# A change to a kernel

A Trainium2 kernel in Tile for eight cores. Each change is traced through the code before it is run; then its result is given, and at the end why.

## The inputs

From the reference program:

~~~python
D_MODEL = 2048
BATCH = 1
SEQ = 256
DEPTH = 2
HEAD_DIM = 128
N_ATTN_HEADS = D_MODEL // (2 * HEAD_DIM)
N_CONV_GROUPS = D_MODEL // (2 * HEAD_DIM)
D_ATTN = N_ATTN_HEADS * HEAD_DIM
D_CONV = N_CONV_GROUPS * HEAD_DIM
D_MIX = D_ATTN + D_CONV
D_IN = 3 * D_ATTN + 3 * D_CONV
SPLIT_POINTS = (D_ATTN, 2 * D_ATTN, 3 * D_ATTN, 3 * D_ATTN + D_CONV, 3 * D_ATTN + 2 * D_CONV)
D_FF = 4 * D_MODEL
CONV_WIDTH = 3
DILATED_CONFIGS = ((128, 1), (512, 4), (2048, 16))
BAND_BLOCK = 128
ROPE_THETA = 10000.0
DEEPNORM_ALPHA = (2 * DEPTH) ** 0.25
DEEPNORM_BETA = (8 * DEPTH) ** -0.25
MOD_SCALE = 0.1
LN_EPS = 1e-5
RMS_EPS = 1e-6
NEG_INF = -1e30
kernel_name = "hymba_dilated_attn_shortconv_deepnorm_adaln"
_drawn_inputs = setup_float32
def setup_float32(seed: int = 0) -> dict:
    key = jax.random.key(0)
    ks = jax.random.split(key, 16)
    f32 = jnp.float32
    col_scale = jnp.ones((D_IN,), f32).at[2 * D_ATTN:3 * D_ATTN].set(DEEPNORM_BETA)
    return {
        "x": jax.random.normal(ks[0], (BATCH, SEQ, D_MODEL), f32),
        "c": jax.random.normal(ks[1], (BATCH, D_MODEL), f32),
        "w_in": jax.random.normal(ks[2], (DEPTH, D_MODEL, D_IN), f32) * (D_MODEL ** -0.5) * col_scale,
        "conv_w": jax.random.normal(ks[3], (DEPTH, CONV_WIDTH, D_CONV), f32) * (CONV_WIDTH ** -0.5),
        "mix_norm_g": 1.0 + 0.02 * jax.random.normal(ks[4], (DEPTH, D_MIX), f32),
        "w_out": jax.random.normal(ks[5], (DEPTH, D_MIX, D_MODEL), f32) * (D_MIX ** -0.5) * DEEPNORM_BETA,
        "w_mod": jax.random.normal(ks[6], (DEPTH, D_MODEL, 6 * D_MODEL), f32) * (D_MODEL ** -0.5) * MOD_SCALE,
        "b_mod": 0.01 * jax.random.normal(ks[7], (DEPTH, 6 * D_MODEL), f32),
        "ln1_g": 1.0 + 0.02 * jax.random.normal(ks[8], (DEPTH, D_MODEL), f32),
        "ln1_b": 0.01 * jax.random.normal(ks[9], (DEPTH, D_MODEL), f32),
        "w_ff1": jax.random.normal(ks[10], (DEPTH, D_MODEL, D_FF), f32) * (D_MODEL ** -0.5) * DEEPNORM_BETA,
        "w_ff2": jax.random.normal(ks[11], (DEPTH, D_FF, D_MODEL), f32) * (D_FF ** -0.5) * DEEPNORM_BETA,
        "ln2_g": 1.0 + 0.02 * jax.random.normal(ks[12], (DEPTH, D_MODEL), f32),
        "ln2_b": 0.01 * jax.random.normal(ks[13], (DEPTH, D_MODEL), f32),
    }
def setup_float32(seed=0):
    import zlib
    import numpy as np
    out = dict(_drawn_inputs(seed))
    spreads = {}
    factors = {'mix_norm_g': 5.493, 'ln1_b': 3.199, 'ln2_b': 3.284}
    for name, (base, spread) in spreads.items():
        noise = np.random.default_rng([zlib.crc32(name.encode()), seed]).standard_normal(out[name].shape)
        drawn = base * np.exp(spread * noise) if base else spread * noise
        out[name] = __import__('jax').numpy.asarray(drawn.astype(out[name].dtype))
    for name, factor in factors.items():
        out[name] = (out[name] * factor).astype(out[name].dtype)
    return out
def setup_inputs():
    return {k: jnp.asarray(v).astype(jnp.bfloat16) for k, v in setup_float32(0).items()}
~~~

## The kernel

This version passes the check below. Parts that the changes do not touch are left out, as marked.

~~~python
import math
import numpy as np
import concourse.bass as bass
from concourse import mybir
BF = mybir.dt.bfloat16
F32 = mybir.dt.float32
ALU = mybir.AluOpType
ACTF = mybir.ActivationFunctionType
ALL8 = ("core_a", "core_b", "hbm")
GROUPS = [list(range(8))]
D = 2048
S = 256
T = 128
L = 2
HD = 128
ALPHA = float((2 * L) ** 0.25)
LN_EPS = 1e-5
RMS_EPS = 1e-6
SCALE = HD ** -0.5
NEG = -1e30
NSLOT = 12
MAXOUT = 4
PW = 2 * (T + 2) + 4
def input_shard_spec():
    return {
        "x": (None, None, ALL8),
        "w_in": (None, None, "core_a"),
        "mix_norm_g": (None, ALL8),
        "w_out": (None, None, ALL8),
        "ln1_g": (None, ALL8),
        "ln1_b": (None, ALL8),
        "w_ff1": (None, None, ALL8),
        "w_ff2": (None, ALL8, None),
    }
# ... lines 35 to 46 left out
    ident = np.eye(128)
# ... lines 48 to 58 left out
def kernel(tc, ins, outs):
# ... lines 60 to 67 left out
    ET = mybir.EngineType
# ... lines 69 to 78 left out
    ):
        st1 = const.tile([20, 256], BF, name="st1")
        st2 = const.tile([16, 256], BF, name="st2")
        tb = const.tile([128, 768], BF, name="tb")
        xt = const.tile([128, 2, 256], BF, name="xt")
        selt = const.tile([128, 4], F32, name="selt")
        gb = const.tile([128, D], BF, name="gb")
        tf = const.tile([128, 384], F32, name="tf")
# ... lines 87 to 100 left out
        ident = tb[:, 0:128]
# ... lines 102 to 105 left out
        am, cm, esc, ebi = (selt[:, i : i + 1] for i in range(4))
        ones = const.tile([128, 128], BF, name="ones")
        nc.vector.memset(ones[:], 1.0)
        zz = const.tile([128, 512], BF, name="zz")
        nc.vector.memset(zz[:], 0.0)
        def warm(n):
            pw = pst.tile([128, 512], F32, name="st")
            for _ in range(n):
                nc.tensor.matmul(pw[:], ones[:], zz[:], start=True, stop=True)
        sgn = const.tile([128, 2], BF, name="sgn")
        nc.vector.memset(sgn[:, 0:1], -1.0 / D)
        nc.vector.memset(sgn[:, 1:2], 1.0 / D)
        epst = const.tile([128, 1], F32, name="epst")
        nc.vector.memset(epst[:], LN_EPS)
        nc.gpsimd.memset(gb[:], 0.0)
        rcp = [const.tile([128, 128], BF, name="rcp%d" % h) for h in range(2)]
        abp = [const.tile([128, 2, 128], BF, name="abp%d" % i) for i in range(3)]
        for a in (*rcp, *abp):
            nc.vector.memset(a[:], 0.0)
        identf = const.tile([128, 128], F32, name="identf")
        nc.vector.tensor_copy(identf[:], ident)
        prm1 = const.tile([128, 2, 20], F32, name="prm1")
        prm2 = const.tile([128, 2, 16], F32, name="prm2")
        def params(stage, prm, n):
            pt0 = pst.tile([128, 2, n], BF, name="st")
            for t in range(2):
                nc.tensor.transpose(pt0[:, t, :], stage[:, t * 128 : (t + 1) * 128], ident[0:n, 0:n])
            nc.vector.tensor_copy(prm[:], pt0[:])
        params(st1, prm1, 20)
        ex = const.tile([128, 2, 8], F32, name="ex")
# ... lines 136 to 138 left out
        cond = const.tile([128, 8, 2], BF, name="cond")
# ... lines 140 to 142 left out
        def lnp(i, l):
            return prm2[:, :, 2 * i + l]
        ubuf, vbuf, mbuf, rbuf = {}, {}, {}, {}
        for h in range(2):
            ubuf[h] = comm.tile([128, 8, PW], BF, name="uall%d" % h)
            mbuf[h] = comm.tile([128, 8, 2 * T], BF, name="mall%d" % h)
            rbuf[h] = comm.tile([128, 8, 2 * T], BF, name="rall%d" % h)
            vbuf[h] = comm.tile([128, 8, PW], BF, name="vall%d" % h)
        abuf = comm.tile([128, 8, 4], BF, name="aball")
# ... lines 152 to 154 left out
        pace = [MAXOUT]
        def stream(dst, src, after=None):
            d = nc.sync.dma_start(out=dst, in_=src)
            if len(chain) >= pace[0]:
                tc.add_manual_dep(d.ins, chain[-pace[0]].ins.name, sync_dep, reason="pace")
            if after is not None:
                tc.add_manual_dep(d.ins, after.ins.name, sync_dep, reason="yield to an exchange")
            chain.append(d)
        def load(src, k, parts=4, after=None):
            w = wp.tile([128, 4096], BF, name="w")
            wv = w[:].rearrange("p (k c) -> p k c", k=k)
            for a in range(0, k, k // parts):
                stream(wv[:, a : a + k // parts], src[:, a : a + k // parts], after if a == 0 else None)
            return wv
        def load_mod(l, v, after=None):
            src = ins["w_mod"][l].rearrange("(k p) (v c) -> p k v c", p=128, v=6)
            return load(src[:, :, v, bass.ds(pid * 256, 256)], 16, after=after)
        def load_in(l, s):
            src = ins["w_in"][l].rearrange("(k p) (s c) -> p k s c", p=128, s=3)
            return load(src[:, :, s, bass.ds((pid % 4) * 256, 256)], 16)
        def load_out(l, after=None):
            return load(ins["w_out"][l].rearrange("(k p) c -> p k c", p=128), 16, after=after)
        def load_ff1(l, j):
            src = ins["w_ff1"][l].rearrange("(k p) c -> p k c", p=128)
            return load(src[:, :, j * 256 : (j + 1) * 256], 16)
        def load_ff2(l, j):
            src = ins["w_ff2"][l].rearrange("(k p) c -> p k c", p=128)
            return load(src[:, :, j * 512 : (j + 1) * 512], 8)
        modt = const.tile([128, L, 6, 2], F32, name="modt")
        def mod_vec(l, v, wv):
            pm = pst.tile([128, 2], F32, name="st")
            for t in range(2):
                for k in range(16):
                    nc.tensor.matmul(
                        pm[:, t : t + 1],
                        wv[:, k, t * 128 : (t + 1) * 128],
                        cond[:, k // 2, k % 2 : k % 2 + 1],
                        start=k == 0,
                        stop=k == 15,
                    )
            m = modt[:, l, v, :]
            b = prm1[:, :, 8 + l * 6 + v]
            if v in (1, 2, 4, 5):
                nc.vector.scalar_tensor_tensor(m, pm[:], 1.0, b, op0=ALU.add, op1=ALU.add)
            else:
                nc.vector.tensor_tensor(m, pm[:], b, op=ALU.add)
        fold = const.tile([128, L, 2, 4, 2], F32, name="fold")
        def fold_vec(l, which, sc, sh):
            g, b = lnp(2 * which, l), lnp(2 * which + 1, l)
            f = fold[:, l, which]
            nc.vector.tensor_tensor(f[:, 0, :], g, sc, op=ALU.mult)
            nc.vector.tensor_tensor(f[:, 1, :], b, sc, op=ALU.mult)
            nc.vector.tensor_tensor(f[:, 1, :], f[:, 1, :], sh, op=ALU.add)
            nc.vector.tensor_scalar(f[:, 2, :], g, ALPHA, None, op0=ALU.mult)
            nc.vector.tensor_scalar(f[:, 3, :], b, ALPHA, None, op0=ALU.mult)
        xres = [const.tile([128, 2, T], F32, name="xres%d" % h) for h in range(2)]
        kT = const.tile([128, 2, S], BF, name="kT")
        vT = const.tile([128, 2, 2, T], BF, name="vT")
        pc = const.tile([128, 2, 2 + S], BF, name="pc")
        nc.vector.memset(pc[:], 0.0)
        wd = const.tile([128, L, 3, 2, 128], BF, name="wd")
        hT = [const.tile([128, 8, T], BF, name="hT%d" % h) for h in range(2)]
        abr = const.tile([128, 4, 256], BF, name="abr")
        def conv_diag(l):
            for i in range(3):
                for g in range(2):
                    nc.scalar.activation(
                        wd[:, l, i, g], ident, ACTF.Identity,
                        scale=prm2[:, g, 10 + 3 * l + i : 11 + 3 * l + i],
                    )
        with tc.collective(replica_groups=GROUPS, shared_outs=shared, sems=20) as cc:
            sems = iter(cc.sems)
            def allgather(dst, src):
                r = next(sems)
                inc = cc.remote_dma_broadcast_einops(
                    dst[:].bitcast(F32), src[:].bitcast(F32), remote_sem=r, repeat="R p f -> S p R f"
                )
                cc.wait_inc(r, inc, acquire=[dst[:]])
            def alltoall(dst, src):
                r = next(sems)
                inc = cc.remote_dma_broadcast_einops(
                    dst[:], src[:], remote_sem=r, rearrange="R p S f -> S p R f"
                )
                cc.wait_inc(r, inc, acquire=[dst[:]])
            def moving(buf, k, n):
                o = (k % 2) * (T + 2)
                return buf[:, k // 2, o : o + n]
            def proj_mm(ps, w, buf, g, n, more):
                for k in range(16):
                    nc.tensor.matmul(
                        ps[:, g, 0:n],
                        w[:, k, g * 128 : (g + 1) * 128],
                        moving(buf, k, n),
                        start=k == 0 and (g == 0 or not more),
                        stop=k == 15 and not more,
                    )
            def ab_copy(ps, s):
                nc.vector.tensor_copy(abp[s % 3][:, :, 0:2], ps[:, :, T : T + 2])
            def ab_rows(s):
                pt = pst.tile([128, 2, 128], BF, name="st")
                for g in range(2):
                    nc.tensor.transpose(pt[:, g, :], abp[s % 3][:, g, :], ident)
                nc.scalar.activation(
                    abr[:, s, :], pt[:].rearrange("p g c -> p (g c)"), ACTF.Identity
                )
            def ab_mm(w, s):
                pa = pst.tile([128, 2, 2], F32, name="st")
                for g in range(2):
                    for k in range(16):
                        nc.tensor.matmul(
                            pa[:, g, :],
                            w[:, k, g * 128 : (g + 1) * 128],
                            abuf[:, k // 2, 2 * (k % 2) : 2 * (k % 2) + 2],
                            start=k == 0,
                            stop=k == 15,
                        )
                nc.vector.tensor_copy(abp[s][:, :, 0:2], pa[:])
            def rank2(ps, s, rows):
                for g in range(2):
                    nc.tensor.matmul(
                        ps[:, g, 0:T],
                        abr[:, s, g * 128 : (g + 1) * 128],
                        rows[:],
                        start=False,
                        stop=g == 1,
                    )
            def rank2_apart(ps, s, rows):
                pc2 = patt.tile([128, 2, T], F32, name="att")
                for g in range(2):
                    nc.tensor.matmul(
                        pc2[:, g], abr[:, s, g * 128 : (g + 1) * 128], rows[:], start=True, stop=True
                    )
                cr = work.tile([128, 2, T], F32, name="cr")
                nc.scalar.activation(cr[:], pc2[:], ACTF.Identity)
                t1 = work.tile([128, 2, T], F32, name="t1")
                nc.vector.tensor_tensor(t1[:], ps[:, :, 0:T], cr[:], op=ALU.add)
                return t1
            def ln_send(ps, gate, f, h, dst, extra=True):
                z = half.tile([128, 2, T], F32, name="z%d" % h)
                zb = half.tile([128, 2, T], BF, name="zb%d" % h)
                zq = half.tile([128, 2, T], BF, name="zq%d" % h)
                for t in range(2):
                    nc.vector.scalar_tensor_tensor(
                        z[:, t, :], ps[:, t, :], gate[:, t : t + 1], xres[h][:, t, :],
                        op0=ALU.mult, op1=ALU.add,
                    )
                    nc.scalar.activation(zq[:, t], z[:, t], ACTF.Square)
                nc.vector.tensor_copy(zb[:], z[:])
                return [None, z, zb, zq, f, extra]
            def ln_scale(st, h):
                _, z, _, _, f, extra = st
                us = half.tile([128, PW], BF, name="us%d" % h)
                uv = us[:, 0 : 2 * T + 4].rearrange("p (t c) -> p t c", t=2)
                for t in range(2):
                    nc.vector.tensor_scalar(
                        uv[:, t, 0:T], z[:, t, :], f[:, 0, t : t + 1], None, op0=ALU.mult
                    )
                if extra:
                    nc.vector.tensor_copy(uv[:, :, T:], f[:, 0:2, :].rearrange("p i t -> p t i"))
                else:
                    nc.vector.memset(uv[:, :, T:], 0.0)
                st[0] = us
            def ln_stats(st, dst):
                us, z, zb, zq, _, _ = st
                pz = pst.tile([128, 2], F32, name="st")
                for i, a in enumerate((zb, zq)):
                    for t in range(2):
                        nc.tensor.matmul(
                            pz[:, i : i + 1], a[:, t, :], sgn[:, i : i + 1], start=t == 0, stop=t == 1
                        )
                ready = nc.vector.tensor_copy(us[:, 2 * T + 4 :].bitcast(F32), pz[:])
                allgather(dst, us)
                return z, ready
            def ln_recv(dst, key):
                s2 = work.tile([128, 2], F32, name="s2")
# ... lines 330 to 335 left out
                var = work.tile([128, 2], F32, name="var")
# ... lines 337 to 344 left out
                cols = half.tile([128, 2], F32, name="cols" + key)
# ... lines 346 to 348 left out
            def ln_rows(rc, key):
                pt = pst.tile([128, T], BF, name="st")
                nc.tensor.transpose(pt[:], rc[:], ident)
                rows = half.tile([128, T], BF, name="rows" + key)
                nc.scalar.activation(rows[:], pt[:], ACTF.Identity)
                return rows
            def ln_bcast(cols, key):
                pb = pst.tile([128, 2, T], F32, name="st")
                for i in range(2):
                    nc.tensor.transpose(
                        pb[:, i, :], cols[:, i : i + 1].broadcast_to([128, 128]), identf[:]
                    )
                bc = half.tile([128, 2, T], F32, name="bc" + key)
                nc.scalar.activation(bc[:], pb[:], ACTF.Identity)
                return bc
            def new_xres(z, bc, f, h):
                rb = bc[:, 0].unsqueeze(1).broadcast_to([128, 2, T])
                nb = bc[:, 1].unsqueeze(1).broadcast_to([128, 2, T])
                nc.gpsimd.tensor_tensor(z[:], z[:], rb, op=ALU.mult)
                nc.gpsimd.tensor_tensor(z[:], z[:], nb, op=ALU.add)
                for t in range(2):
                    nc.gpsimd.tensor_scalar(
                        xres[h][:, t, :], z[:, t, :], f[:, 2, t : t + 1], f[:, 3, t : t + 1],
                        op0=ALU.mult, op1=ALU.add,
                    )
            def attention(l, h, xb):
                cs = cos[:, h * T : (h + 1) * T].unsqueeze(1).broadcast_to([128, 2, T])
                sn = sin[:, h * T : (h + 1) * T].unsqueeze(1).broadcast_to([128, 2, T])
                qr = half.tile([128, 2, T], BF, name="qr%d" % h)
                nb = h + 1
                nk = nb * T
                for s, dst in ((0, qr[:]), (1, kT[:, :, h * T : (h + 1) * T])):
                    t1 = work.tile([128, 2, T], BF, name="t1b")
                    nc.vector.tensor_tensor(t1[:], xb[:, s], cs, op=ALU.mult)
                    t2 = work.tile([128, 2, T], BF, name="t2b")
                    nc.vector.tensor_tensor(t2[:], xb[:, s], sn, op=ALU.mult)
                    yield
                    pr = patt.tile([128, 2, T], F32, name="att")
# ... lines 387 to 391 left out
                for g in range(2):
                    pss = patt.tile([128, nk], F32, name="att")
                    nc.tensor.matmul(pss[:], qr[:, g, :], kT[:, g, 0:nk], start=True, stop=True)
                    sm = work.tile([128, 256], F32, name="sm")
                    mx = work.tile([128, 2], F32, name="mx")
# ... lines 397 to 401 left out
                    p = work.tile([128, 256], BF, name="p")
                    nc.scalar.activation(
                        p[:, 0:nk], sm[:, 0:nk], ACTF.Exp, bias=mx[:, 1:2], scale=SCALE
                    )
                    sc.append(p)
                yield
                pv = patt.tile([128, 2, T], BF, name="att")
                for g in range(2):
                    nc.tensor.transpose(pv[:, g, :], xb[:, 2, g, :], ident)
                nc.vector.tensor_copy(vT[:, :, h, :], pv[:])
                o = 2 + h * T
                nc.vector.tensor_tensor(pc[:, :, o : o + T], xb[:, 1], xb[:, 2], op=ALU.mult)
                yield
                pt = half.tile([128, 2, 2, T], BF, name="pt%d" % h)
                for g in range(2):
                    ppt = patt.tile([128, 2, T], BF, name="att")
                    for b in range(nb):
                        nc.tensor.transpose(ppt[:, b, :], sc[g][:, b * T : (b + 1) * T], ident)
                    nc.vector.tensor_copy(pt[:, g, 0:nb], ppt[:, 0:nb])
                pcv = patt.tile([128, 2, T], F32, name="att")
                for g in range(2):
                    for i in range(3):
                        nc.tensor.matmul(
                            pcv[:, g, :], wd[:, l, i, g], pc[:, g, o - 2 + i : o - 2 + i + T],
                            start=i == 0, stop=i == 2,
                        )
                cv = half.tile([128, 2, T], F32, name="cv%d" % h)
                nc.vector.scalar_tensor_tensor(
                    cv[:], pcv[:], cm, xb[:, 0], op0=ALU.mult, op1=ALU.mult
                )
                yield
                po = [patt.tile([128, T], F32, name="att") for g in range(2)]
                pl = patt.tile([128, 2, T], F32, name="att")
                osel = half.tile([128, 2, T], F32, name="osel%d" % h)
                sq = half.tile([128, 2, T], BF, name="sq%d" % h)
                l2 = half.tile([128, 2, T], BF, name="l2%d" % h)
                for g in range(2):
                    for b in range(nb):
                        nc.tensor.matmul(
                            po[g][:], vT[:, g, b, :], pt[:, g, b, :], start=b == 0, stop=b == nb - 1
                        )
                for b in range(nb):
                    nc.tensor.matmul(pl[:], ones[:], pt[:, :, b, :], start=b == 0, stop=b == nb - 1)
                nc.scalar.activation(l2[:], pl[:], ACTF.Square, scale=esc, bias=ebi)
                for g in range(2):
                    nc.vector.scalar_tensor_tensor(
                        osel[:, g], po[g][:], am, cv[:, g], op0=ALU.mult, op1=ALU.add
                    )
                    nc.scalar.activation(sq[:, g], osel[:, g], ACTF.Square)
                yield
                rr = half.tile([128, 2, T], F32, name="rr%d" % h)
                ms = half.tile([128, 2 * T], BF, name="ms%d" % h)
                for g in range(2):
                    pms = patt.tile([128, T], F32, name="att")
                    nc.tensor.matmul(pms[:], ones[:], sq[:, g], start=True, stop=False)
                    nc.tensor.matmul(pms[:], ones[:], l2[:, g], start=False, stop=True)
                    nc.scalar.activation(rr[:, g], pms[:], ACTF.Ln, scale=1.0 / HD)
                    nc.scalar.activation(rr[:, g], rr[:, g], ACTF.Exp, scale=-0.5)
                    nc.vector.scalar_tensor_tensor(
                        ms[:, g * T : (g + 1) * T], osel[:, g], prm2[:, g, 8 + l : 9 + l], rr[:, g],
                        op0=ALU.mult, op1=ALU.mult,
                    )
                allgather(mbuf[h], ms)
                yield
            pend = {}
            w0, w1_ = load_mod(0, 0), load_mod(0, 1)
            ws = [load_in(0, 0)]
            stream(tb[:, 256:768], b_dram[:, 256:768])
            ws.append(load_in(0, 1))
            stream(tf[:], f_dram[:, :])
            ws.append(load_in(0, 2))
            px = []
            for h in range(2):
                p = patt.tile([128, 2, T], BF, name="att")
# ... lines 476 to 480 left out
            for h in range(2):
                us = half.tile([128, PW], BF, name="us%d" % h)
# ... lines 483 to 488 left out
            for h in range(2):
                us, uv = us0[h]
                for t in range(2):
                    nc.vector.tensor_scalar(
                        uv[:, t, 0:T], px[h][:, t, :],
                        modt[:, 0, 1, t : t + 1], modt[:, 0, 0, t : t + 1],
                        op0=ALU.mult, op1=ALU.add,
                    )
                allgather(ubuf[h], us)
            params(st2, prm2, 16)
            conv_diag(0)
            zin = {}
            bcs = {}
            holds = [None] * 4
            for l in range(L):
                last = l == L - 1
                wm = {v: load_mod(l, v, after=holds[i + 1]) for i, v in enumerate((2, 4, 3))}
                wo = load_out(l)
                pace[0] = 3 if last else MAXOUT
                xb = [half.tile([128, 3, 2, T], BF, name="xb%d" % h) for h in range(2)]
                att = [attention(l, h, xb[h]) for h in range(2)]
                pss = {}
                fin = fold[:, 0, 1]
                def sec_mm(h, s, g):
                    if g == 0:
                        pss[h, s] = pacc.tile([128, 2, T + 2], F32, name="acc")
                    proj_mm(pss[h, s], ws[s], ubuf[h], g, T, l > 0)
                def sec_out(h, s):
                    ps = pss[h, s]
                    if l == 0:
                        nc.scalar.activation(xb[h][:, s], ps[:, :, 0:T], ACTF.Identity)
                    else:
                        rb = bcs[h][:, 0].unsqueeze(1).broadcast_to([128, 2, T])
                        rank2(ps, s, pend[h][0])
                        nc.vector.tensor_tensor(xb[h][:, s], ps[:, :, 0:T], rb, op=ALU.mult)
                def sec(h, s):
                    sec_mm(h, s, 0)
                    sec_mm(h, s, 1)
                    sec_out(h, s)
                def A():
                    next(att[0])
                def B():
                    next(att[1])
                def recv(h):
                    pend[h] = ln_recv(ubuf[h], "u%d" % h)
                def rows(h):
                    pend[h] = (ln_rows(pend[h][0], "u%d" % h), pend[h][1])
                    bcs[h] = ln_bcast(pend[h][1], "u%d" % h)
                def recv(h):
                    pend[h] = ln_recv(ubuf[h], "u%d" % h)
                def rows(h):
                    pend[h] = (ln_rows(pend[h][0], "u%d" % h), pend[h][1])
                    bcs[h] = ln_bcast(pend[h][1], "u%d" % h)
                def M(v):
                    mod_vec(l, v, wm[v])
                def out_mm(h, ps, t):
                    for k in range(16):
                        nc.tensor.matmul(
                            ps[:, t, :],
                            wo[:, k, t * 128 : (t + 1) * 128],
                            mbuf[h][:, k // 2, (k % 2) * T : (k % 2 + 1) * T],
                            start=k == 0,
                            stop=k == 15,
                        )
                if l == 0:
                    sec(0, 0)
                    A()
                    sec(1, 0)
                    A()
                    B()
                    sec(0, 1)
                    A()
                    B()
                    sec_mm(1, 1, 0)
                    A()
                    sec_mm(1, 1, 1)
                    sec_out(1, 1)
                    sec_mm(0, 2, 0)
                    A()
                    B()
                    sec_mm(0, 2, 1)
                    sec_out(0, 2)
                    B()
                    sec_mm(1, 2, 0)
                    A()
                    A()
                    sec_mm(1, 2, 1)
                    A()
                    sec_out(1, 2)
                    B()
                    B()
                    A()
                    M(2)
                    B()
                    B()
                    M(4)
                    B()
                    M(3)
                    warm(5)
                else:
                    recv(0)
                    sec_mm(0, 0, 0)
                    rows(0)
                    sec_mm(0, 0, 1)
                    sec_out(0, 0)
                    A()
                    sec_mm(0, 1, 0)
                    A()
                    sec_mm(0, 1, 1)
                    sec_out(0, 1)
                    A()
                    sec_mm(0, 2, 0)
                    A()
                    sec_mm(0, 2, 1)
                    A()
                    sec_out(0, 2)
                    recv(1)
                    sec_mm(1, 0, 0)
                    A()
                    A()
                    rows(1)
                    sec_mm(1, 0, 1)
                    A()
                    sec_out(1, 0)
                    B()
                    sec_mm(1, 1, 0)
                    A()
                    B()
                    sec_mm(1, 1, 1)
                    sec_out(1, 1)
                    B()
                    new_xres(zin[0], bcs[0], fin, 0)
                    new_xres(zin[1], bcs[1], fin, 1)
                    sec_mm(1, 2, 0)
                    B()
                    sec_mm(1, 2, 1)
                    B()
                    sec_out(1, 2)
                    M(2)
                    B()
                    B()
                    M(4)
                    M(3)
                    B()
                w1 = [load_ff1(l, j) for j in range(4)]
                if last:
                    wm5 = load_mod(l, 5)
                w2 = [load_ff2(l, j) for j in range(3)]
                if not last:
                    wm0 = load_mod(l + 1, 0)
                w2.append(load_ff2(l, 3))
                if not last:
                    wm5 = load_mod(l, 5)
                    wm1 = load_mod(l + 1, 1)
                if not last:
                    wnext = [load_in(l + 1, s) for s in range(3)]
                po = [pacc.tile([128, 2, T], F32, name="acc") for h in range(2)]
                out_mm(0, po[0], 0)
                out_mm(0, po[0], 1)
                if l > 0:
                    B()
                f1 = fold[:, l, 0]
                zf = {}
                st = ln_send(po[0], modt[:, l, 2], f1, 0, vbuf[0])
                fold_vec(l, 0, modt[:, l, 4], modt[:, l, 3])
                ln_scale(st, 0)
                if l > 0:
                    zf[0], _ = ln_stats(st, vbuf[0])
                    warm(4)
                out_mm(1, po[1], 0)
                if l == 0:
                    zf[0], _ = ln_stats(st, vbuf[0])
                out_mm(1, po[1], 1)
                st = ln_send(po[1], modt[:, l, 2], f1, 1, vbuf[1])
                ln_scale(st, 1)
                zf[1], _ = ln_stats(st, vbuf[1])
                if l == 0:
                    nc.gpsimd.dma_start(out=gb[0:1, :], in_=ins["ln2_g"][L - 1 : L, :])
# ... lines 667 to 669 left out
                def f_mm(h, j, g):
                    if g == 0:
                        pf[h, j] = pacc.tile([128, 2, T + 2], F32, name="acc")
                    proj_mm(pf[h, j], w1[j], vbuf[h], g, T + 2 if h == 0 else T, h == 1)
                def f_out(h, j):
                    ps = pf[h, j]
# ... lines 676 to 680 left out
                    r = work.tile([128, 2, T], F32, name="r")
                    rb = bcf[h][:, 0].unsqueeze(1).broadcast_to([128, 2, T])
                    nc.vector.scalar_tensor_tensor(
                        r[:], src[:], 0.0, rb, op0=ALU.max, op1=ALU.mult
                    )
                    nc.scalar.activation(hT[h][:, 2 * j : 2 * j + 2, :], r[:], ACTF.Square)
                def f_recv(h):
                    rws[h] = ln_recv(vbuf[h], "v%d" % h)
                def f_rows(h):
                    rws[h] = (ln_rows(rws[h][0], "v%d" % h), rws[h][1])
                    bcf[h] = ln_bcast(rws[h][1], "v%d" % h)
                warm(4)
                f_recv(0)
                if l == 0:
                    order = [(0, 0), (0, 1), (1, 0), (1, 1), (0, 2), (1, 2), (0, 3), (1, 3)]
                else:
                    order = [(0, 0), (0, 1), (0, 2), (1, 0), (0, 3), (1, 1), (1, 2), (1, 3)]
                b_at = order.index((1, 0))
                for i, (h, j) in enumerate(order):
                    f_mm(h, j, 0)
                    if i == b_at:
                        f_recv(1)
                    if i > 0:
                        ph, pj = order[i - 1]
                        if ph == 0:
                            ab_rows(pj)
                    f_mm(h, j, 1)
                    if h == 0:
# ... lines 709 to 713 left out
                    if i > 0:
                        f_out(*order[i - 1])
                f_out(*order[-1])
                new_xres(zf[0], bcf[0], f1, 0)
                new_xres(zf[1], bcf[1], f1, 1)
                if not last:
                    conv_diag(l + 1)
                fs = [half.tile([128, 8, 2 * T], BF, name="fs%d" % h) for h in range(2)]
                def g_mm(h, j):
                    ps = pacc.tile([128, 4, T], F32, name="acc")
                    for i in range(4):
                        for k in range(8):
                            nc.tensor.matmul(
                                ps[:, i, :],
                                w2[j][:, k, i * 128 : (i + 1) * 128],
                                hT[h][:, k, :],
                                start=k == 0,
                                stop=k == 7,
                            )
                    cp = nc.scalar.activation(
                        fs[h][:, 2 * j : 2 * j + 2, :].rearrange("p s f -> p (s f)"),
                        ps[:].rearrange("p i f -> p (i f)"),
                        ACTF.Identity,
                    )
                    if j == 3:
                        holds[h] = cp
                f2 = fold[:, l, 1]
                def reduce_send(h):
                    ps = pacc.tile([128, 2, T], F32, name="acc")
                    for r in range(8):
                        nc.tensor.matmul(
                            ps[:].rearrange("p t f -> p (t f)"), ident, rbuf[h][:, r, :],
                            start=r == 0, stop=r == 7,
                        )
                    return ln_send(ps, modt[:, l, 5], f2, h, ubuf[h], extra=False)
                if last:
                    mod_vec(l, 5, wm5)
                    nc.vector.tensor_copy(f2[:, 0, :], lnp(2, l))
                def a_send(h):
                    st = reduce_send(h)
                    ln_scale(st, h)
                    return st
                def finish_mm(h):
                    pys = []
                    for c in range(4):
                        py = (pacc if c % 2 else patt).tile(
# ... lines 760 to 768 left out
                def finish(h):
                    rc, cols = ln_recv(ubuf[h], "u%d" % h)
                    yt = half.tile([128, 8, 2 * T], BF, name="fs%d" % h)
# ... lines 772 to 789 left out
                if last:
# ... lines 791 to 795 left out
                    st = a_send(0)
                    g_mm(1, 2)
                    ln_stats(st, ubuf[0])
                    g_mm(1, 3)
                    alltoall(rbuf[1], fs[1])
                    finish(0)
                    st = a_send(1)
                    ln_stats(st, ubuf[1])
                    warm(8)
                    finish(1)
                else:
                    for j in range(4):
                        g_mm(0, j)
                    alltoall(rbuf[0], fs[0])
                    mod_vec(l + 1, 0, wm0)
                    g_mm(1, 0)
                    mod_vec(l, 5, wm5)
                    mod_vec(l + 1, 1, wm1)
                    fold_vec(l, 1, modt[:, l + 1, 1], modt[:, l + 1, 0])
                    abc = half.tile([128, 4], BF, name="abc")
                    nc.vector.tensor_copy(
                        abc[:].rearrange("p (t i) -> p t i", t=2), f2[:, 0:2, :].rearrange("p i t -> p t i")
                    )
                    allgather(abuf, abc)
                    st = a_send(0)
                    g_mm(1, 1)
                    zin[0], holds[2] = ln_stats(st, ubuf[0])
                    g_mm(1, 2)
                    g_mm(1, 3)
                    alltoall(rbuf[1], fs[1])
                    for s in range(3):
                        ab_mm(wnext[s], s)
                    for s in range(3):
                        ab_rows(s)
                    st = a_send(1)
                    zin[1], holds[3] = ln_stats(st, ubuf[1])
                    ws = wnext
~~~

## The check

Each version is built for the chip and then run in the instruction-level simulator with its race detector on. The run must end, and the outputs must be finite and agree with the reference within bounds. A version can fail by a data race, a semaphore race, a deadlock, NaN or inf, wrong values, a read of memory that it has not written, or a refusal by the build. The simulator fills memory that was never written with NaN and refuses most reads of bytes that still belong to an earlier tile. Tile gives a tile its slot at its first write; tiles of one tag take their slots in the order in which the code first writes them, while other ready work may be reordered; a deadlock over slots is found when the kernel is built. The race detector takes semaphore waits and drains, with what follows from them, as order. Queue order serves between TensorE's matmuls and transposes, except in the row-tile case below; on another engine it does not order a compute instruction's write after an earlier compute instruction's read, whatever the distance. It also counts as data races, when nothing orders them, two engines on one PSUM bank and 32-partition quadrant, reads included; two matmuls from different row tiles of one tiling mode into one bank and quadrant; and two Pool instructions in which different Q7 cores both read or both write the same 16 partitions, the cores being counted from each operand's start partition. A wait on an engine's compute instruction covers its earlier compute instructions. Most reads of SBUF or PSUM bytes last written under another tensor's name are refused, padding included.

## Change 1, to the kernel above

~~~diff
--- before.py
+++ after.py
@@ -199,14 +199,16 @@
             else:
                 nc.vector.tensor_tensor(m, pm[:], b, op=ALU.add)
         fold = const.tile([128, L, 2, 4, 2], F32, name="fold")
-        def fold_vec(l, which, sc, sh):
+        def fold_a(l, which, sc):
             g, b = lnp(2 * which, l), lnp(2 * which + 1, l)
             f = fold[:, l, which]
             nc.vector.tensor_tensor(f[:, 0, :], g, sc, op=ALU.mult)
             nc.vector.tensor_tensor(f[:, 1, :], b, sc, op=ALU.mult)
-            nc.vector.tensor_tensor(f[:, 1, :], f[:, 1, :], sh, op=ALU.add)
             nc.vector.tensor_scalar(f[:, 2, :], g, ALPHA, None, op0=ALU.mult)
             nc.vector.tensor_scalar(f[:, 3, :], b, ALPHA, None, op0=ALU.mult)
+        def fold_b(l, which, sh):
+            f = fold[:, l, which]
+            nc.vector.tensor_tensor(f[:, 1, :], f[:, 1, :], sh, op=ALU.add)
         xres = [const.tile([128, 2, T], F32, name="xres%d" % h) for h in range(2)]
         kT = const.tile([128, 2, S], BF, name="kT")
         vT = const.tile([128, 2, 2, T], BF, name="vT")
@@ -239,15 +241,16 @@
             def moving(buf, k, n):
                 o = (k % 2) * (T + 2)
                 return buf[:, k // 2, o : o + n]
-            def proj_mm(ps, w, buf, g, n, more):
-                for k in range(16):
-                    nc.tensor.matmul(
-                        ps[:, g, 0:n],
-                        w[:, k, g * 128 : (g + 1) * 128],
-                        moving(buf, k, n),
-                        start=k == 0 and (g == 0 or not more),
-                        stop=k == 15 and not more,
-                    )
+            def proj_mm(ps, w, buf, part, n, more):
+                for k in range(8 * part, 8 * part + 8):
+                    for g in range(2):
+                        nc.tensor.matmul(
+                            ps[:, g, 0:n],
+                            w[:, k, g * 128 : (g + 1) * 128],
+                            moving(buf, k, n),
+                            start=k == 0 and g == 0,
+                            stop=k == 15 and g == 1 and not more,
+                        )
             def ab_copy(ps, s):
                 nc.vector.tensor_copy(abp[s % 3][:, :, 0:2], ps[:, :, T : T + 2])
             def ab_rows(s):
@@ -413,11 +416,11 @@
                 nc.vector.tensor_tensor(pc[:, :, o : o + T], xb[:, 1], xb[:, 2], op=ALU.mult)
                 yield
                 pt = half.tile([128, 2, 2, T], BF, name="pt%d" % h)
-                for g in range(2):
-                    ppt = patt.tile([128, 2, T], BF, name="att")
+                ppt = patt.tile([128, 2, nb, T], BF, name="att")
+                for g in range(2):
                     for b in range(nb):
-                        nc.tensor.transpose(ppt[:, b, :], sc[g][:, b * T : (b + 1) * T], ident)
-                    nc.vector.tensor_copy(pt[:, g, 0:nb], ppt[:, 0:nb])
+                        nc.tensor.transpose(ppt[:, g, b, :], sc[g][:, b * T : (b + 1) * T], ident)
+                nc.vector.tensor_copy(pt[:, :, 0:nb], ppt[:])
                 pcv = patt.tile([128, 2, T], F32, name="att")
                 for g in range(2):
                     for i in range(3):
@@ -430,33 +433,32 @@
                     cv[:], pcv[:], cm, xb[:, 0], op0=ALU.mult, op1=ALU.mult
                 )
                 yield
-                po = [patt.tile([128, T], F32, name="att") for g in range(2)]
+                po = patt.tile([128, 2, T], F32, name="att")
                 pl = patt.tile([128, 2, T], F32, name="att")
                 osel = half.tile([128, 2, T], F32, name="osel%d" % h)
                 sq = half.tile([128, 2, T], BF, name="sq%d" % h)
                 l2 = half.tile([128, 2, T], BF, name="l2%d" % h)
+                for b in range(nb):
+                    nc.tensor.matmul(pl[:], ones[:], pt[:, :, b, :], start=b == 0, stop=b == nb - 1)
                 for g in range(2):
                     for b in range(nb):
                         nc.tensor.matmul(
-                            po[g][:], vT[:, g, b, :], pt[:, g, b, :], start=b == 0, stop=b == nb - 1
-                        )
-                for b in range(nb):
-                    nc.tensor.matmul(pl[:], ones[:], pt[:, :, b, :], start=b == 0, stop=b == nb - 1)
+                            po[:, g], vT[:, g, b, :], pt[:, g, b, :], start=b == 0, stop=b == nb - 1
+                        )
                 nc.scalar.activation(l2[:], pl[:], ACTF.Square, scale=esc, bias=ebi)
-                for g in range(2):
-                    nc.vector.scalar_tensor_tensor(
-                        osel[:, g], po[g][:], am, cv[:, g], op0=ALU.mult, op1=ALU.add
-                    )
-                    nc.scalar.activation(sq[:, g], osel[:, g], ACTF.Square)
+                nc.vector.scalar_tensor_tensor(
+                    osel[:], po[:], am, cv[:], op0=ALU.mult, op1=ALU.add
+                )
+                nc.scalar.activation(sq[:], osel[:], ACTF.Square)
                 yield
                 rr = half.tile([128, 2, T], F32, name="rr%d" % h)
                 ms = half.tile([128, 2 * T], BF, name="ms%d" % h)
-                for g in range(2):
-                    pms = patt.tile([128, T], F32, name="att")
-                    nc.tensor.matmul(pms[:], ones[:], sq[:, g], start=True, stop=False)
-                    nc.tensor.matmul(pms[:], ones[:], l2[:, g], start=False, stop=True)
-                    nc.scalar.activation(rr[:, g], pms[:], ACTF.Ln, scale=1.0 / HD)
-                    nc.scalar.activation(rr[:, g], rr[:, g], ACTF.Exp, scale=-0.5)
+                pms = patt.tile([128, 2, T], F32, name="att")
+                nc.tensor.matmul(pms[:], ones[:], l2[:], start=True, stop=False)
+                nc.tensor.matmul(pms[:], ones[:], sq[:], start=False, stop=True)
+                nc.scalar.activation(rr[:], pms[:], ACTF.Ln, scale=1.0 / HD)
+                nc.scalar.activation(rr[:], rr[:], ACTF.Exp, scale=-0.5)
+                for g in range(2):
                     nc.vector.scalar_tensor_tensor(
                         ms[:, g * T : (g + 1) * T], osel[:, g], prm2[:, g, 8 + l : 9 + l], rr[:, g],
                         op0=ALU.mult, op1=ALU.mult,
@@ -499,12 +501,11 @@
             conv_diag(0)
             zin = {}
             bcs = {}
-            holds = [None] * 4
+            late = [None]
             for l in range(L):
                 last = l == L - 1
-                wm = {v: load_mod(l, v, after=holds[i + 1]) for i, v in enumerate((2, 4, 3))}
                 wo = load_out(l)
-                pace[0] = 3 if last else MAXOUT
+                wm = {v: load_mod(l, v) for v in (2, 4, 3)}
                 xb = [half.tile([128, 3, 2, T], BF, name="xb%d" % h) for h in range(2)]
                 att = [attention(l, h, xb[h]) for h in range(2)]
                 pss = {}
@@ -551,31 +552,37 @@
                             stop=k == 15,
                         )
                 if l == 0:
-                    sec(0, 0)
-                    A()
-                    sec(1, 0)
-                    A()
-                    B()
-                    sec(0, 1)
+                    sec_mm(0, 0, 0)
+                    sec_mm(0, 0, 1)
+                    sec_out(0, 0)
+                    A()
+                    sec_mm(1, 0, 0)
+                    sec_mm(1, 0, 1)
+                    A()
+                    sec_out(1, 0)
+                    B()
+                    sec_mm(0, 1, 0)
+                    sec_mm(0, 1, 1)
+                    sec_out(0, 1)
                     A()
                     B()
                     sec_mm(1, 1, 0)
                     A()
                     sec_mm(1, 1, 1)
                     sec_out(1, 1)
+                    A()
+                    B()
                     sec_mm(0, 2, 0)
-                    A()
-                    B()
                     sec_mm(0, 2, 1)
                     sec_out(0, 2)
                     B()
                     sec_mm(1, 2, 0)
                     A()
+                    B()
                     A()
                     sec_mm(1, 2, 1)
-                    A()
                     sec_out(1, 2)
-                    B()
+                    A()
                     B()
                     A()
                     M(2)
@@ -583,81 +590,82 @@
                     B()
                     M(4)
                     B()
-                    M(3)
-                    warm(5)
                 else:
                     recv(0)
                     sec_mm(0, 0, 0)
+                    sec_mm(0, 0, 1)
+                    ab_mm(ws[0], 0)
                     rows(0)
-                    sec_mm(0, 0, 1)
+                    ab_rows(0)
+                    late[0] = a_send(1)
                     sec_out(0, 0)
                     A()
+                    zin[1], _ = ln_stats(late[0], ubuf[1])
                     sec_mm(0, 1, 0)
                     A()
+                    ab_mm(ws[1], 1)
                     sec_mm(0, 1, 1)
+                    ab_rows(1)
                     sec_out(0, 1)
                     A()
-                    sec_mm(0, 2, 0)
-                    A()
-                    sec_mm(0, 2, 1)
-                    A()
-                    sec_out(0, 2)
                     recv(1)
                     sec_mm(1, 0, 0)
                     A()
+                    sec_mm(1, 0, 1)
                     A()
                     rows(1)
-                    sec_mm(1, 0, 1)
-                    A()
+                    sec_mm(0, 2, 0)
                     sec_out(1, 0)
                     B()
+                    ab_mm(ws[2], 2)
+                    sec_mm(0, 2, 1)
+                    ab_rows(2)
+                    sec_out(0, 2)
+                    B()
                     sec_mm(1, 1, 0)
                     A()
-                    B()
                     sec_mm(1, 1, 1)
+                    A()
                     sec_out(1, 1)
+                    B()
+                    sec_mm(1, 2, 0)
+                    A()
+                    B()
+                    sec_mm(1, 2, 1)
+                    A()
+                    sec_out(1, 2)
                     B()
                     new_xres(zin[0], bcs[0], fin, 0)
                     new_xres(zin[1], bcs[1], fin, 1)
-                    sec_mm(1, 2, 0)
-                    B()
-                    sec_mm(1, 2, 1)
-                    B()
-                    sec_out(1, 2)
+                    B()
+                    B()
                     M(2)
-                    B()
-                    B()
-                    M(4)
-                    M(3)
                     B()
                 w1 = [load_ff1(l, j) for j in range(4)]
                 if last:
                     wm5 = load_mod(l, 5)
-                w2 = [load_ff2(l, j) for j in range(3)]
-                if not last:
-                    wm0 = load_mod(l + 1, 0)
-                w2.append(load_ff2(l, 3))
+                w2 = [load_ff2(l, j) for j in range(4)]
                 if not last:
                     wm5 = load_mod(l, 5)
                     wm1 = load_mod(l + 1, 1)
+                    wm0 = load_mod(l + 1, 0)
                 if not last:
                     wnext = [load_in(l + 1, s) for s in range(3)]
                 po = [pacc.tile([128, 2, T], F32, name="acc") for h in range(2)]
                 out_mm(0, po[0], 0)
                 out_mm(0, po[0], 1)
-                if l > 0:
-                    B()
                 f1 = fold[:, l, 0]
                 zf = {}
                 st = ln_send(po[0], modt[:, l, 2], f1, 0, vbuf[0])
-                fold_vec(l, 0, modt[:, l, 4], modt[:, l, 3])
+                if l > 0:
+                    B()
+                    M(4)
+                fold_a(l, 0, modt[:, l, 4])
+                M(3)
+                fold_b(l, 0, modt[:, l, 3])
                 ln_scale(st, 0)
-                if l > 0:
-                    zf[0], _ = ln_stats(st, vbuf[0])
-                    warm(4)
+                zf[0], _ = ln_stats(st, vbuf[0])
                 out_mm(1, po[1], 0)
-                if l == 0:
-                    zf[0], _ = ln_stats(st, vbuf[0])
                 out_mm(1, po[1], 1)
                 st = ln_send(po[1], modt[:, l, 2], f1, 1, vbuf[1])
                 ln_scale(st, 1)
@@ -691,10 +699,7 @@
                     bcf[h] = ln_bcast(rws[h][1], "v%d" % h)
                 warm(4)
                 f_recv(0)
-                if l == 0:
-                    order = [(0, 0), (0, 1), (1, 0), (1, 1), (0, 2), (1, 2), (0, 3), (1, 3)]
-                else:
-                    order = [(0, 0), (0, 1), (0, 2), (1, 0), (0, 3), (1, 1), (1, 2), (1, 3)]
+                order = [(0, 0), (0, 1), (1, 0), (0, 2), (1, 1), (0, 3), (1, 2), (1, 3)]
                 b_at = order.index((1, 0))
                 for i, (h, j) in enumerate(order):
                     f_mm(h, j, 0)
@@ -721,24 +726,22 @@
                 fs = [half.tile([128, 8, 2 * T], BF, name="fs%d" % h) for h in range(2)]
                 def g_mm(h, j):
                     ps = pacc.tile([128, 4, T], F32, name="acc")
-                    for i in range(4):
-                        for k in range(8):
+                    for k in range(8):
+                        for i in range(4):
                             nc.tensor.matmul(
                                 ps[:, i, :],
                                 w2[j][:, k, i * 128 : (i + 1) * 128],
                                 hT[h][:, k, :],
-                                start=k == 0,
-                                stop=k == 7,
+                                start=k == 0 and i == 0,
+                                stop=k == 7 and i == 3,
                             )
-                    cp = nc.scalar.activation(
+                    nc.scalar.activation(
                         fs[h][:, 2 * j : 2 * j + 2, :].rearrange("p s f -> p (s f)"),
                         ps[:].rearrange("p i f -> p (i f)"),
                         ACTF.Identity,
                     )
-                    if j == 3:
-                        holds[h] = cp
                 f2 = fold[:, l, 1]
-                def reduce_send(h):
+                def reduce_send(h, l=l, f2=f2):
                     ps = pacc.tile([128, 2, T], F32, name="acc")
                     for r in range(8):
                         nc.tensor.matmul(
@@ -807,26 +810,22 @@
                     for j in range(4):
                         g_mm(0, j)
                     alltoall(rbuf[0], fs[0])
-                    mod_vec(l + 1, 0, wm0)
                     g_mm(1, 0)
                     mod_vec(l, 5, wm5)
+                    g_mm(1, 1)
+                    st = reduce_send(0)
+                    g_mm(1, 2)
                     mod_vec(l + 1, 1, wm1)
-                    fold_vec(l, 1, modt[:, l + 1, 1], modt[:, l + 1, 0])
+                    fold_a(l, 1, modt[:, l + 1, 1])
+                    ln_scale(st, 0)
+                    zin[0], _ = ln_stats(st, ubuf[0])
+                    g_mm(1, 3)
+                    alltoall(rbuf[1], fs[1])
+                    mod_vec(l + 1, 0, wm0)
+                    fold_b(l, 1, modt[:, l + 1, 0])
                     abc = half.tile([128, 4], BF, name="abc")
                     nc.vector.tensor_copy(
                         abc[:].rearrange("p (t i) -> p t i", t=2), f2[:, 0:2, :].rearrange("p i t -> p t i")
                     )
                     allgather(abuf, abc)
-                    st = a_send(0)
-                    g_mm(1, 1)
-                    zin[0], holds[2] = ln_stats(st, ubuf[0])
-                    g_mm(1, 2)
-                    g_mm(1, 3)
-                    alltoall(rbuf[1], fs[1])
-                    for s in range(3):
-                        ab_mm(wnext[s], s)
-                    for s in range(3):
-                        ab_rows(s)
-                    st = a_send(1)
-                    zin[1], holds[3] = ln_stats(st, ubuf[1])
                     ws = wnext
~~~

### Trace

1. Hunks in order.
 - `fold_vec` splits into `fold_a` (rows 0 to 3 of `fold[:, l, which]`) and `fold_b` (adds the shift to row 1).
 - `proj_mm` takes `part`: eight k's for both g's, one `start`.
 - `attention`: `ppt` becomes [128,2,nb,T]; `po` and `pms` become single tiles (tag `att`); `osel`, `sq`, `rr` are done in one instruction each.
 - `holds` goes, `late` comes, `wo` loads before `wm`, and pace stays 4.
 - The l=0 and l=1 schedules are rewritten; `ab_mm`, `ab_rows` and `a_send(1)` move into l=1.
 - Load order of `w2`, `wm5`, `wm1`, `wm0`; placement of `M(4)`, `M(3)` and `fold_*`.
 - One FF `order` for both layers; `g_mm` loops k outside; `reduce_send` binds `l` and `f2`; the l=0 tail is reordered.

2. `proj_mm`. The tile is [128,2,130] F32, 1040 bytes, inside one 2 KiB bank. Part 0, k=0, g=0 starts and clears the bank's bits on all quadrants. k=0, g=1 has no start: its columns are disjoint with clear bits, so it overwrites. k=1 adds in both halves. Part 1 covers k=8..15 with no start at k=8, and k=15, g=1 stops when `more` is false; otherwise `rank2` stops at g=1. Does any start fall between the parts in that bank? The work between parts (`A`, `ab_mm`, `f_recv`) writes other tiles, and two live tiles share no bank. The Trainium skill's PSUM page gives this one-`first_mm`, disjoint-columns idiom as valid. `rank2` then adds where bits are set. `stop` has no effect on the chip.

3. `g_mm`: [128,4,128] F32 is exactly 2048 bytes. Start at k=0, i=0 only; i=1..3 at k=0 overwrite clear bits; k=1..7 add. The sum is the same as before.

4. Attention shapes. `ppt` at nb=2 is 2·2·128·2 = 1024 bytes, at nb=1 512. The copy is `pt[:, :, 0:nb]` from `ppt[:]`, both [128,2,nb,128]. Transposes are 128 even columns each, and never accumulate. `po` is 1024 bytes: g=0 finishes b=0..nb-1 before g=1's start, which clears bits and not data. `pms` accumulates `l2` then `sq` with N=256, both full width. `osel` reads one PSUM input, `cv` from SBUF and a [128,1] scalar. All legal.

5. The generator needs nine nexts per half. Old l=0 calls A nine times and B nine times, and old A2 runs before `sec(0, 1)`, so a yield lies in the left-out lines after `pr`. Stages: 1-2 for s=0, 3-4 for s=1, 5 scores, 6 vT/pc, 7 pt/conv, 8 po, 9 send.
 New l=0: A1, A2, B1, (0,1) out, A3, B2, A4, (1,1) out, A5, B3, (0,2) out, B4, A6, B5, A7, (1,2) out, A8, B6, A9, M2, B7, B8, M4, B9. A3 has `xb[0][:,1]`, B3 has `xb[1][:,1]`, A6 has `xb[0][:,2]`, B6 has `xb[1][:,2]`; B5 has kT from A4 and B4. Nine and nine.
 New l=1: A1, A2, A3 after (0,1), A4, A5, B1 after (1,0), B2 after (0,2), A6, A7, B3 after (1,1), A8, B4, A9, B5 after (1,2), B6, B7, B8, and B9 after `ln_send(po[0]...)`. Nine and nine; `mbuf[1]` is sent before `out_mm(1, ...)`.

6. New crossing: B5 now precedes A7 at l=0, so four `p` tiles would be live where old code had two. Can `work` slots lock? Two slots are the least the old code could build with, since A5 holds both. Then B5's Exp waits for A7's transposes. Those need `sc` (already written) and an `att` slot behind B5's two `pss`. Each `pss` is evacuated into `sm`, and A's `sm` tiles are free after A's Exps, so two `sm` suffice. Nothing in A7's transposes needs B5's `p`. No cycle; Exp only starts later.

7. `late[0] = a_send(1)` at l=1. Which definition runs? `a_send` and `reduce_send` are rebound only further down, so both are l=0's, and the defaults hold `l=0` and `fold[:,0,1]`. It reads `modt[:,0,5]` (written by `mod_vec(l, 5, wm5)`), `xres[1]` (left by l=0's FF `new_xres`, next changed after this), `rbuf[1]` (acquired by its alltoall) and `f[:,0]` (`fold_a`). With `extra=False`, row 1 is not read and the tail is zeroed. `ln_stats(late[0], ubuf[1])` precedes `recv(1)` and every `sec_mm(1, ...)`.
 Peer overwrite of `ubuf[1]`: l=0 reads feed `ms` for half 1, whose gather every core took before going on. `rbuf[1]` is rewritten only after `u1`, which needs each core's reduce. Closed.

8. `abr` readers: `sec_out(0, 0)` follows `ab_mm(ws[0], 0)` and `ab_rows(0)`; `sec_out(0, 1)` follows s=1; `sec_out(1, 0)` uses s=0; `sec_out(0, 2)` follows s=2. `abuf` is gathered at the end of l=0, after `fold_b`, so `abc` carries the finished row 1. `ws` is already `wnext`.

9. Fold order. `fold_a(l, 0, modt 4)` follows M(4) in both layers, M(3) then `fold_b`, then `ln_scale(st, 0)` with extra rows. At the tail, `reduce_send(0)` follows `mod_vec(l, 5)`, and `ln_scale` follows `fold_a`. `new_xres` uses rows 2 and 3 from `fold_a`. All written before reading.

10. Weight slots, assuming `NSLOT` = 12: loads 0-4 initial; 5 wo; 6-8 wm; 9-12 w1; 13-16 w2; 17 wm5; 18 wm1; 19 wm0; 20-22 wnext; 23 wo; 24-26 wm; 27-30 w1; 31 wm5; 32-35 w2. Load n needs n-11 releases. Load 16 needs 5 (0-4); load 22 needs 11 (0-12 gives 13); load 31 needs 20 (0-19 gives 20); load 35 needs 24 (0-22 plus M(2)'s load 24). None of those readers needs the load that waits for it.

11. `acc`: at most two are open, (0,0) with the late reduce, then (1,0) with (0,2), as in the FF pipeline. The reduce tile is freed by `ln_send`, independent of `sec_out(0, 0)`. `att` demand falls.

12. FF order: b_at = 2. `ab_rows(0)` at i=1, `(1)` at i=2, `(2)` at i=4, `(3)` at i=6; `f_out(1, j)` runs at i=3, 5, 7 and at the end, so rows precede. `ab_copy` (0,3) reuses `abp[0]` after `ab_rows(0)`. The `f_rows` calls are in left-out lines; no step rests on them beyond the unchanged `b_at`.

13. Semaphores: gathers and alltoalls are moved, not added: 11 for l=0 including the start and 8 for l=1, 19 of 20, each its own, in the same order on all cores.

14. Forecast: nothing found fails. The riskiest new access is the late reduce at l=1, closed by `def reduce_send(h, l=l, f2=f2)` and by `zin[1], _ = ln_stats(late[0], ubuf[1])` standing before `recv(1)`. Residual risk lies in unseen slot counts.

Verdict before the run: it passes the check (chance of passing: 85 in 100).

### Result

The version passed the check.

## Why change 1 passed

A near version read memory that it had not written, or went out of bounds:

~~~text
concourse.bass_interp.WorkerFailure: Worker process crashed during simulation: 2 (exit code 1), 3 (exit code 1), 4 (exit code 1), 5 (exit code 1), 6 (exit code 1), 7 (exit code 1), 8 (exit code 1)
Worker 2 raised RuntimeError: Attempt to read data for sbuf tensor modt_189 (id: 36) accessed memory that's uninitialized
(The other workers' errors are in this exception's `raised`, and on stderr.)
~~~

From that version to this one:

~~~diff
--- before.py
+++ after.py
@@ -742,5 +742,5 @@
                     )
                 f2 = fold[:, l, 1]
-                def reduce_send(h):
+                def reduce_send(h, l=l, f2=f2):
                     ps = pacc.tile([128, 2, T], F32, name="acc")
                     for r in range(8):
~~~

The riskiest place is `late[0] = a_send(1)` in the second trip of `for l in range(L)`. `a_send` and `reduce_send` are rebound further down in that trip, so this call still runs the functions made in the first. A Python closure, however, reads the loop variable when it is called, and by then `l` is 1. That scoping rule comes from the code's language, not from the chip.

In the near version, `def reduce_send(h):` therefore passes `modt[:, l, 5]` as `modt[:, 1, 5]` to `ln_send`. The only writer of those bytes is `mod_vec(l, 5, wm5)` under `if last`, which the code reaches after the late send. The message names `modt_189` as uninitialized. It gives no index, but the header is the only line that differs, so the slice is pinned.

`def reduce_send(h, l=l, f2=f2):` fixes `l` at 0 when the function is made. The gate is then `modt[:, 0, 5]`, written by `mod_vec(l, 5, wm5)` in the first trip before `st = reduce_send(0)`. The `f2` default changes nothing at this call, because `f2 = fold[:, l, 1]` is reassigned only later in the second trip.

The rest of the move holds too: `zin[1], _ = ln_stats(late[0], ubuf[1])` stands before `recv(1)`, the first second-trip reader of `ubuf[1]`.

The trace in hindsight. The forecast was right. Step 7 decided it: it asked "Which definition runs?" and found that the defaults hold `l=0`.

Step 13 is false in "11 for l=0 including the start and 8 for l=1". The late gather into `ubuf[1]` is issued in the second trip, so the count is 10 and 9. The sum of 19 out of 20 stands, counting one alltoall into `rbuf[0]` that must lie in left-out lines.

Steps 6, 10 and 11 assumed pool depths and, in step 6, left-out score lines. The pass settles that these orders build without a slot deadlock, not the assumed depths. Step 12 leaned on the left-out `f_rows` and `ab_copy` calls. It also calls `b_at` unchanged: the line is, but its value is not. In the second layer the old `order` gives 3 and the new one 2, so `f_recv(1)` moves one place earlier there; in the first layer it is 2 in both. Step 1 is loose on `rr`, which takes two instructions, `ACTF.Ln` and `ACTF.Exp`; neither slip touches the verdict.

To carry over. When a change calls a function defined in one loop trip from the next trip, check every loop variable that it reads: find its value at the call, and whether the bytes it then indexes are already written.
